# A change to a kernel

A Trainium2 kernel in raw Bass. Each change is traced through the code before it is run; then its result is given, and at the end why.

## The inputs

From the reference program:

~~~python
D_MODEL = 1024
BATCH = 1
SEQ = 512
DEPTH = 1
GRID_W = 64
CTX_LEN = 256
RET_HEADS = 4
RET_DK = 128
RET_DV = 128
RET_CHUNK = 128
GLA_HEADS = 4
GLA_DK = 64
GLA_DV = 128
GLA_RANK = 16
GLA_TAU = 16.0
GLA_CHUNK = 64
RET_WIDTH = RET_HEADS * RET_DV
GLA_WIDTH = GLA_HEADS * GLA_DV
D_MIX = RET_WIDTH + GLA_WIDTH
D_FF = 2816
N_MOD = 9
ROPE_BASE = 10000.0
EPS = 1e-6
IN_WIDTHS = (RET_HEADS * RET_DK, RET_HEADS * RET_DK, RET_WIDTH, RET_WIDTH,
             GLA_HEADS * GLA_DK, GLA_HEADS * GLA_DK, GLA_WIDTH, GLA_WIDTH, GLA_RANK, GLA_RANK)
IN_COLS = sum(IN_WIDTHS)
IN_SPLITS = tuple(int(v) for v in np.cumsum(IN_WIDTHS)[:-1])
N_ATTN_HEADS = 8
HEAD_DIM = 64
ATTN_WIDTH = N_ATTN_HEADS * HEAD_DIM
N_RG_BLOCKS = 8
RG_WIDTH = 512
RG_BLOCK = RG_WIDTH // N_RG_BLOCKS
MIX_WIDTH = ATTN_WIDTH + RG_WIDTH
IN_COLS_2 = 3 * ATTN_WIDTH + 2 * RG_WIDTH
DILATED_PATTERNS = ((128, 1), (512, 4), (2048, 16))
BAND_BLOCK = 64
ROPE_THETA = 10000.0
CONV_WIDTH = 4
RG_C = 8.0
def setup_inputs(seed=0):
    out = dict(first_inputs(seed))
    for name, value in second_inputs(seed + 1).items():
        if name != "x":
            out[name + "_2"] = value
    return out
def setup_inputs(seed=0):
    import zlib
    import numpy as np
    out = dict(_drawn_inputs(seed))
    spreads = {}
    factors = {'norm1_w': 5.843,
     'ret_norm_w': 6.61,
     'gla_norm_w': 6.976,
     'norm3_w': 6.271,
     'rg_a_b_2': 8.0,
     'rg_x_b_2': 8.0,
     'norm_cross_g_2': 8.0,
     'norm_mem_g_2': 6.988,
     'norm_mlp_g_2': 5.491}
    for name, (base, spread) in spreads.items():
        noise = np.random.default_rng([zlib.crc32(name.encode()), seed]).standard_normal(out[name].shape)
        drawn = base * np.exp(spread * noise) if base else spread * noise
        out[name] = jnp.asarray(drawn.astype(out[name].dtype))
    for name, factor in factors.items():
        out[name] = (out[name] * factor).astype(out[name].dtype)
    return out
~~~

## The kernel

This version passes the check below. Parts that the changes do not touch are left out, as marked.

~~~python
import math
from contextlib import ExitStack
import numpy as np
import concourse.bass as bass
from concourse import mybir
P = 128
D = 1024
KC = D // P
LAT, CTX = 512, 256
TOK = LAT + CTX
HALF = TOK // 2
DFF = 2816
# ... lines 13 to 16 left out
NMOD = 9
EPS = 1e-6
RING = 4
PANEL = KC * P
# ... lines 21 to 50 left out
P_CO = P_CQ + 4
P_MLP = P_CO + 4
N_PANELS = P_MLP + 2 * DFF2 // P
# ... lines 54 to 65 stand in the diff
WIN_ALONE = 18
WIN_CONTEXT = 16
FILL = (18, 19, 20, 21)
# ... lines 69 to 74 left out
DH = 64
# ... lines 76 to 82 left out
TILES = TOK // P
LT = LAT // P
HEADS = 4
LR_COLS = 48
LR_ROWS = 112
UW = 896
LEVELS = (1, 2, 4, 8, 16, 32, 64)
MASKED = len(LEVELS)
TOP = MASKED + 2
# ... lines 92 to 99 stand in the diff
    with ExitStack() as stack:
        KB = 1024
        origin = -(-nc.sbuf_base // 64) * 64
        def at(name, cols, offset, dt=f32, rows=P):
            return nc.alloc_sbuf_tensor_at(name, [rows, cols], dt, offset=origin + offset)
        R_RAW, R_HI, R_LO, R_XL, R_XC, R_H, R_G = 0, 16 * KB, 32 * KB, 48 * KB, 64 * KB, 72 * KB, 120 * KB
        R_TMP, R_ADA, R_VEC = 168 * KB, 180 * KB, 202 * KB
# ... lines 107 to 124 left out
        up_b = at("up_b", TOK, R_TMP)
        p7s = at("p7s", HALF, R_TMP + 6 * KB)
        s3 = at("s3", 512, R_TMP + 3 * KB)
        act_a = at("act_a", 2 * TOK, R_TMP)
        prod = at("prod", 2 * TOK, R_TMP + 6 * KB)
        ada_at = (R_MORE, R_H + 6 * KB, R_H + 30 * KB, R_G + 33 * KB, R_H + 15 * KB, R_H + 39 * KB, R_G, R_G + 8 * KB)
        ada_f = [at(f"ada_f{k}", KC * ADA_COLS, ada_at[k]) for k in range(KC)]
# ... lines 132 to 142 stand in the diff
        eps_t, zero_t, row_sel = eps_zero[:, 0:1], eps_zero[:, 1:2], eps_zero[:, 2:4]
        head_rms = at("head_rms", 2 * LT, R_VEC + 2336)
        rms = at("rms", LT + TILES, R_VEC + 5952)
        v_sum = at("v_sum", TILES * HEADS, R_VEC + 4992)
# ... lines 147 to 153 stand in the diff
        gg = at("gg", HEADS * LAT, R_G + 28 * KB)
        gf = at("gf", 2 * TOK, R_G + 36 * KB)
        gb = at("gb", 2 * TOK, R_G + 42 * KB)
        rv = at("rv", LT * 512, R_ADA)
        gv = at("gv", LT * 512, R_ADA + 8 * KB)
        gq = at("gq", 2 * LAT, R_ADA + 16 * KB)
# ... lines 160 to 186 left out
        s_gla = at("s_gla", 2 * TILES * LAT, R_G)
        ctx_k = [at(f"ctx_k{hp}", 2 * CTX, R_G + (12 + 12 * hp) * KB) for hp in range(2)]
        q_lv = at("q_lv", 2 * LAT, R_ADA)
        k_lv = at("k_lv", 2 * LAT, R_ADA + 4 * KB)
        d_lv = at("d_lv", 4 * LAT, R_H + 32 * KB)
        cum = at("cum", 4 * LAT, R_H + 40 * KB)
# ... lines 193 to 202 stand in the diff
        ru = at("ru", 4 * LAT, R_G + 24 * KB)
        ry = at("ry", 4 * LAT, R_G + 32 * KB)
        ck = at("ck", HEADS * CTX, R_G + 40 * KB)
        cv = at("cv", 2 * 512, R_G + 44 * KB)
        cs_in = at("cs_in", 2 * LAT, R_ADA)
        pos_i = at("pos_i", LAT, R_ADA + 4 * KB, i32)
        angle = at("angle", LAT, R_ADA + 6 * KB)
        turns = at("turns", LAT, R_ADA + 8 * KB)
        cs2 = at("cs2", 2 * LAT, R_TMP + 8 * KB)
        mem_sq = at("mem_sq", KC * CTX, R_ADA + 10 * KB)
        mem_sum = at("mem_sum", CTX, R_ADA + 18 * KB)
# ... lines 214 to 220 stand in the diff
        prob_b = at("prob_b", P_BUFS // 2 * LAT, R_XC)
        stat = at("stat", 3 * P_BUFS, R_ADA + 16 * KB)
        inv_diag = at("inv_diag", P_BUFS * P, R_ADA + 17 * KB)
        prob_t = [[at("prob_t00", LT * LAT, R_H + 32 * KB), at("prob_t01", LT * LAT, R_ADA)],
                  [at("prob_t10", LT * LAT, R_G + 24 * KB), at("prob_t11", LT * LAT, R_G + 32 * KB)]]
        uc = at("uc", 4 * LAT, R_ADA)
        rg_sb = at("rg_sb", 16 * P, R_ADA + 8 * KB)
# ... lines 228 to 232 left out
        ps = stack.enter_context(nc.psum_tensor("ps", [P, 8 * 512], f32))
        def bank(b, n=512, c0=0):
            return ps[:, b * 512 + c0:b * 512 + c0 + n]
        sems = {}
        def sem(name):
            sems[name] = stack.enter_context(nc.semaphore(name))
            return sems[name]
        raw_ready = [sem(f"raw_ready{s}") for s in range(RING)]
        hi_done, lo_done, panel_done = sem("hi_done"), sem("lo_done"), sem("panel_done")
        ada_ready = [sem(f"ada_ready{s}") for s in range(ADA_RING)]
# ... lines 243 to 249 stand in the diff
        condt_loaded, condt_ready, ada_mods = sem("condt_loaded"), sem("condt_ready"), sem("ada_mods")
        act_chain, dve_chain = sem("act_chain"), sem("dve_chain")
        mods_ready = sem("mods_ready")
        silu_done, up_evac, ghi_done, g_ready, down_evac = (sem(n) for n in ("silu_done", "up_evac", "ghi_done", "g_ready", "down_evac"))
        sq_ready, sum_done, stats_ready, root_ready, diag_ready, rstd_ready, xn_ready, hhi_done, h_ready = (
            sem(n) for n in ("sq_ready", "sum_done", "stats_ready", "root_ready", "diag_ready", "rstd_ready", "xn_ready", "hhi_done",
                             "h_ready"))
        out_done = sem("out_done")
        small_loaded = sem("small_loaded")
        mem_loaded, pos_loaded, win2_evac, cs_arg, cs_ready, rope2_done, bias_loaded, rg_loaded, cq_evac = (
            sem(n) for n in ("mem_loaded", "pos_loaded", "win2_evac", "cs_arg", "cs_ready", "rope2_done", "bias_loaded", "rg_loaded", "cq_evac"))
        a_scores, a_max, a_exp, a_prob, a_trans, a_copied, a_values = (
            sem(n) for n in ("a_scores", "a_max", "a_exp", "a_prob", "a_trans", "a_copied", "a_values"))
        rg_conv, rg_gates, rg_sig, rg_la, rg_exp, rg_v, rg_root, rg_hid = (
            sem(n) for n in ("rg_conv", "rg_gates", "rg_sig", "rg_la", "rg_exp", "rg_v", "rg_root", "rg_hid"))
        ls_exp, lsig_ready = sem("ls_exp"), sem("lsig_ready")
        lr_lo_done = sem("lr_lo_done")
        lr_split, lr_pe, lr_act, gate_act, gate_dve = (sem(n) for n in ("lr_split", "lr_pe", "lr_act", "gate_act", "gate_dve"))
        win_evac, rope_loaded, rope_done, u_loaded, masks_loaded = (
            sem(n) for n in ("win_evac", "rope_loaded", "rope_done", "u_loaded", "masks_loaded"))
        decay_made, exp_ready, s_ready, s_evac, pv_done = (sem(n) for n in ("decay_made", "exp_ready", "s_ready", "s_evac", "pv_done"))
        o_ready, o_copied, osq_ready, var_ready, oroot_ready, o_scaled, ohi_done, mix_ready = (
            sem(n) for n in ("o_ready", "o_copied", "osq_ready", "var_ready", "oroot_ready",
                             "o_scaled", "ohi_done", "mix_ready"))
        means_ready, rows_ready = sem("means_ready"), sem("rows_ready")
        mem_squared, mem_summed, mem_stats, mem_root, mem_inverse, mem_hi, mem_ready = (
            sem(n) for n in ("mem_squared", "mem_summed", "mem_stats", "mem_root", "mem_inverse", "mem_hi", "mem_ready"))
        lat_rows, gelu_done = sem("lat_rows"), sem("gelu_done")
        cum_ready, hdiag_ready, spread_ready = sem("cum_ready"), sem("hdiag_ready"), sem("spread_ready")
        rv_copied = sem("rv_copied")
        pair_rows = sem("pair_rows")
        last_ready = sem("last_ready")
        keys_ready = sem("keys_ready")
        h32_done, t_sums, t_rounded, t_ready, t4_rounded, t4_ready = (
            sem(n) for n in ("h32_done", "t_sums", "t_rounded", "t_ready", "t4_rounded", "t4_ready"))
        s_made, s_hi, s_lo, prod_done, seeded, x_silu, b_made, p1_made, g1_rounded, out_half = (
            sem(n) for n in ("s_made", "s_hi", "s_lo", "prod_done", "seeded", "x_silu", "b_made", "p1_made", "g1_rounded", "out_half"))
        qk_copied, v_centred = sem("qk_copied"), sem("v_centred")
        d_ready, x_ready, qk_ready, unit_ready, unit_dve, unit_act, ctx_arg, ctx_exp = (
            sem(n) for n in ("d_ready", "x_ready", "qk_ready", "unit_ready", "unit_dve", "unit_act", "ctx_arg", "ctx_exp"))
# ... lines 290 to 300 left out
        def apart_means():
            return ps[:, :].rearrange("p (t n) -> p t n", n=2 * 512)[:, :, 512:513].rearrange("p t o -> p (t o)")
# ... lines 303 to 312 left out
        def vcol(name, j=0, n=1):
            return vec[:, VEC_AT[name] + j:VEC_AT[name] + j + n]
# ... lines 315 to 334 left out
        norms = [Norm(0, TOK, (sc(0), sc(1)), (md(0, 0), md(1, 0))),
                 Norm(1, TOK, (sc(2), sc(3)), (md(0, 3), md(1, 3))),
                 Norm(2, LAT, (sc(4),), (md(0, 6),)),
                 Norm(3, LAT, (vc("final_norm_w"),), None, True),
                 Norm(4, LAT, (sc(0),), None),
                 Norm(5, LAT, (vc("norm_cross_g_2"),), None),
# ... lines 341 to 343 left out
        def hidden_groups():
            f, rows = 0, []
            f = FF
            for layer, (p0, T, sizes, gated) in ((1, (P_FFN2, LAT, FF_GROUPS, True)), (2, (P_MLP, LAT, (8,) * 4, False))):
                p, o = p0, L1_OUTS + (KC, 6 * KC)[layer - 1]
                for n, g in enumerate(sizes):
                    n_up = (2 if gated else 1) * g
                    rows.append(dict(layer=layer, n=n, T=T, g=g, gated=gated, p_up=p, p_down=p + n_up, f0=f, o0=o, last=n == len(sizes) - 1))
                    p += n_up + KC
                    f += g
                    o += KC
# ... lines 355 to 360 stand in the diff
            return L1_OUTS + {1: 0, 2: 1, 3: 4, 4: 4, 5: 5, 6: 6, 7: 10}[n] * KC
        def pair_group(m):
# ... lines 363 to 395 left out
        SELF = attention_items(8, aq, ak, av, DH, LAT, 0, 0, 12)
# ... lines 397 to 423 left out
            return 4 * ((u + 1) % 2) + 2 * a
        def scores_of(a):
# ... lines 426 to 431 stand in the diff
                h = slice(e * KC // 2 * CTX, (e + 1) * KC // 2 * CTX)
# ... lines 433 to 448 stand in the diff
                    sp.wait_ge(ada_used, ada_rows(k - ADA_RING + 1))
                sp.dma_start(ada_w[:, j * D:(j + 1) * D], ada_t[k]).then_inc(ada_ready[j], 16)
            def first_panel(p):
                s = p % RING
                if p >= RING:
                    sp.wait_ge(lo_done, p - RING + 1)
                    sp.dma_start(raw[:, s * PANEL:(s + 1) * PANEL], panels[p]).then_inc(raw_ready[s], 16)
# ... lines 456 to 459 left out
            first_panel(L1_DOWN[0])
            first_panel(L1_DOWN[0] + 1)
# ... lines 462 to 467 stand in the diff
                p0 = L1_DOWN[n] if kind == "d" else pair_panel(n)
                for p in range(p0, p0 + (4 if kind == "d" else 2)):
# ... lines 470 to 476 left out
            with sp.Fori(P_WIN // RING, N_PANELS // RING) as i:
                for s in range(RING):
                    sp.wait_ge(lo_done, (i - 1) * RING + s + 1)
                    sp.dma_start(raw[:, s * PANEL:(s + 1) * PANEL],
                                 panels[ds(i * RING + s, 1)].rearrange("a p n -> (a p) n")).then_inc(raw_ready[s], 16)
            for kc in range(KC):
                sp.wait_ge(xn_ready, norms[7].xn0 + kc + 1)
                sp.dma_start(out[0, :, kc * LAT:(kc + 1) * LAT], x_lat[:, kc * LAT:(kc + 1) * LAT]).then_inc(out_done, 16)
            sp.wait_ge(out_done, 16 * KC)
        @block.gpsimd
        def _(pool):
# ... lines 488 to 505 left out
            pool.memset(ones_k[:, :], 1.0 / D).then_inc(consts, 1)
            pool.memset(eps_t, EPS).then_inc(consts, 1)
# ... lines 508 to 546 left out
        def _(act):
            chain = [0]
            def link(ins):
                chain[0] += 1
                ins.then_inc(act_chain, 1)
                act.wait_ge(act_chain, chain[0])
            def round_panel(s, turn, p_done=None):
                act.wait_ge(raw_ready[s], turn * 16)
                if p_done is not None:
                    act.wait_ge(panel_done, done(p_done))
                sl = slice(s * PANEL, (s + 1) * PANEL)
                act.activation(whi[:, sl], raw[:, sl], ACT.Copy).then_inc(hi_done, 1)
            def round_ahead(p0, i, c):
                q = p0 + c + 2
                round_panel(q % RING, i + (q // RING + 1), i * RING + (q - RING))
            def square(m, kc):
                if m.n == 0:
# ... lines 564 to 572 stand in the diff
            def scaled_hi(m, kc):
                act.wait_ge(down_evac, x_final(m.n) + kc + 1)
                act.activation(split_of(m)[0][:, kc * LAT:(kc + 1) * LAT], x_lat[:, kc * LAT:(kc + 1) * LAT], ACT.Copy,
                               scale=m.A[0](kc)).then_inc(hhi_done, 1)
            def late_root(m):
                act.wait_ge(stats_ready, m.n + 1)
                act.activation(rms[:, 0:LT], bank(1, LT), ACT.Sqrt, bias=eps_t).then_inc(root_ready, 1)
            def square_both(kc):
                if kc >= 2:
                    act.wait_ge(sum_done, 3 * (KC - 1) + 2 * (kc - 1))
                x = x_lat[:, kc * LAT:(kc + 1) * LAT]
                plain, scaled = (act_a[:, 0:LAT], prod[:, TOK:TOK + LAT]) if kc == 0 else (a[:, 0:LAT] for a in squares)
                act.activation(plain, x, ACT.Square).then_inc(sq_ready, 1)
                act.activation(scaled, x, ACT.Square, scale=vcol("final_norm_w", kc)).then_inc(sq_ready, 1)
# ... lines 587 to 589 left out
            def memory_root():
                act.wait_ge(mem_stats, 1)
                act.activation(mem_rms[:, :], bank(7, 2), ACT.Sqrt, bias=eps_t).then_inc(mem_root, 1)
            def memory_hi():
                for kc in range(KC):
                    act.activation(h_hi[:, KC * LAT + kc * CTX:KC * LAT + (kc + 1) * CTX], x_ctx[:, kc * CTX:(kc + 1) * CTX], ACT.Copy,
                                   scale=vcol("norm_mem_g_2", kc)).then_inc(mem_hi, 1)
            def mix_root():
                act.wait_ge(means_ready, 1)
                act.activation(rms[:, 0:2 * LT], rms[:, 0:2 * LT], ACT.Sqrt).then_inc(root_ready, 2)
# ... lines 600 to 602 left out
            def norm_parts(m):
                act.wait_ge(stats_ready, m.n + 1)
                act.activation(rms[:, 0:TILES], bank(4, TILES), ACT.Sqrt, bias=eps_t).then_inc(root_ready, 1)
                for j, (_, n, c0, _) in enumerate(m.segs()):
# ... lines 607 to 611 left out
                    if j == 0:
                        round_panel((P_WIN + 3) % RING, (P_WIN + 3) // RING + 1, P_WIN - 1)
                        split_gates()
            def split_gates():
                act.wait_ge(small_loaded, 64)
                raw_parts = lr_raw[:, :].rearrange("p (k c) -> p k c", c=LR_COLS)
                act.activation(lr_parts[:, :, LR_COLS:64], raw_parts[:, :, 16:32], ACT.Copy)
# ... lines 619 to 631 stand in the diff
                    act.wait_ge(xn_ready, m.xn0 + kc + 1)
                    b = (kc % 2) * TOK
                    for j, (_, n, c0, _) in enumerate(m.segs()):
                        o = h_hi[:, m.at(kc, c0):m.at(kc, c0) + n]
                        if m.B is None:
                            ins = act.activation(o, prod[:, b + c0:b + c0 + n], ACT.Copy)
                        else:
# ... lines 639 to 652 stand in the diff
            def hidden_up(G):
                T, cols = G["T"], token_cols(G["T"])
                per_f = 2 if G["gated"] else 1
                f_per = RING // per_f
                def hidden(i, early=False):
                    for u in range(f_per):
                        if not (early and u == 0):
# ... lines 660 to 664 left out
                        if not G["gated"]:
                            act.wait_ge(up_evac, f + 3)
                            act.activation(prod[:, b:b + T], act_a[:, b:b + T], ACT.Square)
                            act.activation(g_hi[:, ds(fo, T)], act_a[:, b:b + T], ACT.Square).then_inc(ghi_done, 1)
# ... lines 669 to 675 left out
                        act.activation(g_hi[:, ds(fo, T)], prod[:, b:b + T], ACT.Copy).then_inc(ghi_done, 1)
                apart = G["n"] == 0 and G["layer"] == 2
# ... lines 678 to 681 left out
            def first_rounded(f):
                act.wait_ge(panel_done, done(2 * f))
                act.wait_ge(up_evac, f + 2)
                act.activation(columns_of(act_a, 0, TOK), outputs(4 * (f % 2), TOK), ACT.Silu).then_inc(silu_done, 1)
# ... lines 686 to 689 left out
                act.activation(g1_hi[:, f * TOK:(f + 1) * TOK], prod[:, 0:TOK], ACT.Copy).then_inc(ghi_done, 1)
# ... lines 691 to 798 left out
            def head_root(j):
                act.wait_ge(var_ready, j + 1)
                c = j % 2 * LT
                act.activation(head_rms[:, c:c + LT], bank(4, LT, c), ACT.Sqrt, bias=eps_t, scale=float(D // P)).then_inc(oroot_ready, 1)
# ... lines 803 to 820 left out
            def gate_unit(n):
# ... lines 822 to 826 left out
                for b in range(2):
                    ins = act.activation(y[:, b * HALF:(b + 1) * HALF], bank(1 + 4 * hp + 2 * b, HALF), ACT.Identity,
                                         bias=vcol(("gla_gate_b_f", "gla_gate_b_b")[d], hp))
# ... lines 830 to 947 left out
            def context_factors(hp):
# ... lines 949 to 954 left out
                act.activation(x[:, LAT:2 * LAT], suf[:, :], ACT.Exp).then_inc(x_ready, 1)
            def factors(hp, u):
# ... lines 957 to 960 left out
                act.activation(v[:, :, 1, :], v[:, :, 1, :], ACT.Exp).then_inc(x_ready, 1)
# ... lines 962 to 998 left out
            def pair_root(hp):
                act.wait_ge(var_ready, HEADS + hp + 1)
                act.activation(head_rms[:, :], bank(NORM_BANKS[0], 2 * LT), ACT.Sqrt, bias=eps_t, scale=float(D // P)).then_inc(oroot_ready, 1)
# ... lines 1002 to 1006 left out
            def input_projection2():
                act.wait_ge(mem_ready, 1)
                act.wait_ge(cs_arg, 1)
                act.dma_start(rg_sb[:, :], rg_w).then_inc(rg_loaded, 16)
                act.dma_start(bias_sb[:, :], window_bias).then_inc(bias_loaded, 16)
# ... lines 1012 to 1049 left out
            def rg_step(c, step):
# ... lines 1051 to 1060 left out
                elif step == 1:
                    act.wait_ge(rg_la, c + 1)
                    link(act.activation(rg_t[:, :], rg_r[:, :], ACT.Tanh))
                    act.activation(rg_r[:, :], rg_r[:, :], ACT.Exp, scale=-1.0).then_inc(rg_exp, 1)
                else:
                    act.wait_ge(rg_v, c + 1)
                    act.activation(rg_t[:, :], rg_t[:, :], ACT.Sqrt).then_inc(rg_root, 1)
# ... lines 1068 to 1072 left out
            def exponential(A, n):
# ... lines 1074 to 1081 left out
                act.activation(row, src, ACT.Exp, bias=stat[:, sl:sl + 1],
                               scale=-1.0 if A is SELF else r_cols[:, it:it + 1],
# ... lines 1084 to 1127 left out
            def cross_queries():
                for j in range(4):
                    q = P_CQ + j + 2
                    round_panel(q % RING, q // RING + 1, q - RING)
                    if j == 0:
# ... lines 1133 to 1155 stand in the diff
            first_layer()
            norm_parts(norms[1])
# ... lines 1158 to 1161 left out
            act.dma_start(x_ctx[:, :], mem_t).then_inc(mem_loaded, 16)
            act.dma_start(pos_i[:, :], positions.partition_broadcast(P)).then_inc(pos_loaded, 16)
# ... lines 1164 to 1196 left out
        def _(dve):
            chain = [0]
            def link(ins):
                chain[0] += 1
                ins.then_inc(dve_chain, 1)
                dve.wait_ge(dve_chain, chain[0])
            def ada_products(k, w, rows, rows_done):
                for r in range(rows):
                    dve.wait_ge(ada_used, rows_done + r)
                    dve.scalar_tensor_tensor(out=ada_prod[:, :], in0=w, scalar=1.0, in1=cond_b[:, r * D:(r + 1) * D], op0=ALU.mult,
                                             op1=ALU.mult, accum_out=mods[:, r * NMOD * KC + k:r * NMOD * KC + k + 1]).then_inc(ada_used, 1)
# ... lines 1208 to 1218 left out
            def add_squares(m, kc):
                if kc == KC - 1 and m.apart:
                    dve.sem_inc(sum_done, 1)
                    return
                dve.wait_ge(sq_ready, m.n * KC + kc + 1)
                if kc >= 2:
                    dve.wait_ge(sum_done, m.n * (KC - 1) + kc - 1)
                dve.tensor_tensor(act_a[:, 0:m.T], act_a[:, 0:m.T], squares[kc % 2][:, 0:m.T], ALU.add).then_inc(sum_done, 1)
            def add_both(kc):
                dve.wait_ge(sq_ready, 3 * KC + 2 * kc + 2)
                if kc >= 2:
                    dve.wait_ge(sum_done, 3 * (KC - 1) + 2 * (kc - 1))
                dve.tensor_tensor(act_a[:, 0:LAT], act_a[:, 0:LAT], squares[0][:, 0:LAT], ALU.add).then_inc(sum_done, 1)
                dve.tensor_tensor(prod[:, TOK:TOK + LAT], prod[:, TOK:TOK + LAT], squares[1][:, 0:LAT], ALU.add).then_inc(sum_done, 1)
            def token_factors(m):
                if m.n == 4:
                    dve.wait_ge(stats_ready, 5)
                    link(dve.tensor_scalar(rms[:, 0:LT], bank(5, LT), EPS, None, ALU.add))
                    dve.scalar_tensor_tensor(rms[:, LT:2 * LT], rms[:, 0:LT], EPS, bank(5, LT, LT), ALU.mult, ALU.add)\
                        .then_inc(means_ready, 1)
                    dve.wait_ge(root_ready, 5)
                    dve.reciprocal(rms[:, 0:2 * LT], rms[:, 0:2 * LT]).then_inc(diag_ready, 2)
                    return
                n = m.T // P
                dve.wait_ge(root_ready, m.n + 1)
                if m.n == 5:
                    link(dve.reciprocal(rms[:, 0:n], rms[:, 0:n]))
                    dve.tensor_scalar(r_cols[:, 0:LT], rms[:, 0:n], float(P) ** -0.5, None, ALU.mult)
                    link(dve.tensor_scalar(r_cols[:, LT:2 * LT], rms[:, 0:n], -float(P) ** -0.5, None, ALU.mult))
                    return
                dve.reciprocal(rms[:, 0:n], rms[:, 0:n]).then_inc(diag_ready, 1)
# ... lines 1250 to 1254 left out
            def norm_parts(m):
                token_factors(m)
                dve.wait_ge(rstd_ready, m.spreads + 1)
                for j, (xs, n, c0, _) in enumerate(m.segs()):
                    for kc in range(KC + 1):
# ... lines 1260 to 1263 left out
                        if kc > 0:
# ... lines 1265 to 1269 left out
                            dve.scalar_tensor_tensor(h_lo[:, sl], prod[:, b:b + n], m.B[j](k), h_hi[:, sl].bitcast(f32), ALU.add, ALU.subtract)\
# ... lines 1271 to 1274 left out
            def low_gates():
                dve.wait_ge(lr_split, 1)
# ... lines 1277 to 1289 stand in the diff
                        for j, (xs, n, c0, _) in enumerate(m.segs()):
                            o = xs[:, kc * n:(kc + 1) * n] if m.last else prod[:, b + c0:b + c0 + n]
# ... lines 1292 to 1309 left out
            def modulation(k):
                both = mods[:, :].rearrange("p (r m) -> p r m", r=2)
                bias = vcol("ada_b", 0, 2 * KC)[:, k:k + KC + 1:KC].rearrange("p (o q) -> p o q", o=1).broadcast_to([P, 2, 2])
                dve.wait_ge(ada_mods, k + 1)
                dve.tensor_tensor(both[:, :, k:k + KC + 1:KC], bank(5, 4, 4 * k).rearrange("p (q r) -> p r q", r=2), bias, ALU.add)\
                    .then_inc(mods_ready, 1)
                dve.wait_ge(mods_ready, k + 1)
                link(dve.scalar_tensor_tensor(scales[:, 0:2 * KC].rearrange("p (j c) -> p j c", j=2)[:, :, k], both[:, :, KC + k], 1.0,
                                              vcol("norm1_w", k).broadcast_to([P, 2]), ALU.add, ALU.mult))
# ... lines 1319 to 1333 left out
            def final_rows():
                dve.wait_ge(rstd_ready, 5)
                for kc in range(KC):
                    x = x_lat[:, kc * LAT:(kc + 1) * LAT]
                    dve.scalar_tensor_tensor(x, x, vcol("final_norm_w", kc), bank(3), ALU.mult, ALU.mult).then_inc(xn_ready, 1)
            def hidden_up(G):
                T, cols = G["T"], token_cols(G["T"])
                per_f = 2 if G["gated"] else 1
                f_per = RING // per_f
                with dve.Fori(0, G["g"] // f_per) as i:
                    for u in range(f_per):
# ... lines 1345 to 1350 left out
                        if G["gated"]:
                            dve.tensor_tensor(columns_of(prod, b, T), columns_of(act_a, b, T), outputs(4 * u + 2, T), ALU.mult).then_inc(up_evac, 1)
# ... lines 1353 to 1374 left out
            def first_output(f):
# ... lines 1376 to 1378 left out
                dve.tensor_tensor(columns_of(prod, 0, TOK), columns_of(act_a, 0, TOK), outputs(4 * (f % 2) + 2, TOK), ALU.mult).then_inc(up_evac, 1)
                dve.wait_ge(ghi_done, f + 1)
                sl = slice(f * TOK, (f + 1) * TOK)
                dve.tensor_tensor(g1_lo[:, sl], prod[:, 0:TOK], g1_hi[:, sl].bitcast(f32), ALU.subtract).then_inc(g_ready, 1)
# ... lines 1383 to 1431 left out
            def second_norm_vectors():
                dve.wait_ge(ada_used, ada_rows(NMOD * KC))
# ... lines 1434 to 1507 left out
            def hidden_down(G):
                T = G["T"]
# ... lines 1510 to 1838 left out
            def attention(A):
                if A is SELF:
                    dve.wait_ge(bias_loaded, 16)
                scale = float(A["dk"]) ** -0.5
                for n in range(A["n"] + 1):
# ... lines 1844 to 1859 left out
                    if n >= 1:
# ... lines 1861 to 1865 left out
                        if A is SELF:
                            dve.tensor_scalar(inv_diag[:, sl * P:(sl + 1) * P], ident[:, :], inv, None, ALU.mult).then_inc(a_prob, 1)
# ... lines 1868 to 1888 left out
                link(dve.tensor_scalar(o, u_in, w[2], vcol("conv_b_2", c), ALU.mult, ALU.add))
# ... lines 1890 to 1919 left out
                dve.tensor_tensor(o_lo[:, sl], ru[:, c * LAT:(c + 1) * LAT], o_hi[:, sl].bitcast(f32), ALU.subtract).then_inc(mix_ready, 1)
            dve.sem_inc(up_evac, 2)
# ... lines 1922 to 1935 stand in the diff
            input_projection()
            retention()
# ... lines 1938 to 1978 left out
        def _(pe):
# ... lines 1980 to 2009 left out
            def late_stats(m):
                pe.wait_ge(sum_done, (m.n + 1) * (KC - 1))
                if m.n == 4:
# ... lines 2013 to 2015 left out
                    ins.then_inc(stats_ready, 2)
# ... lines 2017 to 2019 left out
                ins.then_inc(stats_ready, 1)
# ... lines 2021 to 2040 left out
            def spread(out, c):
                return pe.transpose(out, rms[:, c:c + 1].broadcast_to([P, P]), ident[:, :])
# ... lines 2043 to 2049 stand in the diff
                    for t in range(LT):
                        ins = pe.matmul(bank(2 * t + 1, 1), squares[(KC - 1) % 2][:, t * P:(t + 1) * P], ones_k[:, 0:1],
                                        start=False, stop=True)
                ins.then_inc(stats_ready, 1)
# ... lines 2054 to 2061 left out
            def modulation_rows(k):
                pe.wait_ge(ada_loaded[k], 16)
                for kc in range(KC):
                    j = kc % 4
                    ins = pe.matmul(ps[32 * j:32 * j + 32, 4 * 512 + k % 2 * ADA_COLS:4 * 512 + (k % 2 + 1) * ADA_COLS], cond_w[:, kc * 32:(kc + 1) * 32],
                                    ada_f[k][:, kc * ADA_COLS:(kc + 1) * ADA_COLS], start=kc < 4, stop=kc >= 4)
                ins.then_inc(ada_rows_done, 1)
            def modulation_columns(k):
                pe.wait_ge(ada_copied, k + 1)
                if k:
                    pe.wait_ge(mods_ready, k)
# ... lines 2073 to 2092 stand in the diff
                        pe.wait_ge(h_ready, kc + 1)
                        w = slice(c * PANEL + kc * P, c * PANEL + (kc + 1) * P)
                        for j, (wt, a) in enumerate(((whi, h_hi), (whi, h_lo), (wlo, h_hi))):
                            for b, c0, n in halves(TOK):
                                ins = pe.matmul(bank(2 * c + b, n), wt[:, w], a[:, hidden_at(kc, c0):hidden_at(kc, c0) + n],
# ... lines 2098 to 2105 stand in the diff
                    if part:
                        pe.wait_ge(lo_done, s + 1)
# ... lines 2108 to 2279 left out
            def project(n, b0, last_use):
                kind, first, n_p = WIN[n]
                T = TOK if kind in ("rk", "gk") else LAT
# ... lines 2283 to 2640 left out
def shape_tables():
# ... lines 2642 to 2645 left out
    for p, d in enumerate(rotary_order(2, 32)):
        pos = (tok // 64) if d < 64 else (tok % 64)
        angle[p] = pos * np.float32(freqs[d % 32])
        sign[p] = -1.0 if d % 64 < 32 else 1.0
    rope_grid = np.concatenate([np.cos(angle), sign * np.sin(angle)], axis=1)
    p = np.arange(P)[:, None]
    u_tab = np.arange(UW)[None, :] - 384 - p
    i = np.arange(P)[None, :]
# ... lines 2654 to 2660 stand in the diff
    pp = np.array([[inv_freq[d % 32], -1.0 if d < 32 else 1.0] for d in order], np.float32)
    i, j = np.arange(LAT)[:, None], np.arange(LAT)[None, :]
    times = sum(((i - j) % dil == 0) & (abs(i - j) <= window // 2) for window, dil in ((128, 1), (512, 4), (2048, 16)))
    bias = np.where(times > 0, np.log(np.maximum(times, 1)) * DH ** 0.5, -1e30)
    bias = bias.reshape(LT, P, LAT).transpose(1, 0, 2).reshape(P, LT * LAT)
    return {"rope_pp_h": pp, "window_bias": bias.astype(np.float32)}
def kernel(**inputs):
# ... lines 2668 to 2671 left out
    def columns(a):
        return a.reshape(-1, P).T
    a = {k: np.asarray(v) for k, v in inputs.items()}
    vecs = np.zeros((P, N_VEC), np.float32)
# ... lines 2676 to 2680 left out
    panels = np.zeros((N_PANELS, P, PANEL), np.float32)
    at = [0]
# ... lines 2683 to 2757 left out
    rg_w = np.zeros((P, 2, 2, 4, P), np.float32)
    for z in range(2):
        for g, name in enumerate(("rg_a_w_2", "rg_x_w_2")):
            for n in range(8):
                r = slice(64 * (n % 2), 64 * (n % 2) + 64)
                rg_w[r, z, g, n // 2, r] = a[name][0, z, n]
    cond = np.concatenate([a["c"][0], a["c_ctx"]])
    lr_w, gate_w = np.zeros((P, KC, LR_COLS), np.float32), np.zeros((LR_ROWS, 512), np.float32)
    for d, name in enumerate(("gla_gate_w_f", "gla_gate_w_b")):
        lr_w[:, :, 32 * d:32 * d + 16] = w[:, 3584 + 16 * d:3600 + 16 * d].reshape(KC, P, 16).transpose(1, 0, 2)
        for r in (32 * d, 64 + 32 * d):
# ... lines 2769 to 2787 stand in the diff
        "rg_w": rg_w.reshape(P, 16 * P),
    }
    nc = bacc.Bacc("TRN2", target_bir_lowering=False, num_devices=1, dynamic_dma_scratch_size=1024)
    args = [nc.dram_tensor(n, v.shape, mybir.dt.from_np(v.dtype), kind="ExternalInput").ap() for n, v in arrays.items()]
    out = nc.dram_tensor("out", (1, P, KC * LAT), mybir.dt.float32, kind="ExternalOutput").ap()
    build(nc, *args, out)
# ... lines 2794 to 2796 left out
~~~

## The check

Each version is built for the chip and then run in the instruction-level simulator with its race detector on. The run must end, and the outputs must be finite and agree with the reference within bounds. A version can fail by a data race, a semaphore race, a deadlock, NaN or inf, wrong values, a read of memory that it has not written, or a refusal by the build. The simulator fills memory that was never written with NaN and refuses most reads of bytes that still belong to an earlier tile.

## Change 1, to the kernel above

~~~diff
--- before.py
+++ after.py
@@ -54,12 +54,13 @@
 assert all(p % RING == 0 for p in (P_WIN, P_WOUT, P_FFN2, P_WIN2, P_WOUT2, P_CQ, P_CO, P_MLP, N_PANELS))
 VEC_WIDTHS = dict(norm1_w=8, norm2_w=8, norm3_w=8, final_norm_w=8, norm_mix_g_2=8, norm_cross_g_2=8, norm_mem_g_2=8,
                   norm_mlp_g_2=8, norm_final_g_2=8, ada_b=72, ret_norm_w=4, gla_norm_w=4, gla_gate_b_f=2,
-                  gla_gate_b_b=2, conv_b_2=4, conv_w_2=16, rg_a_b_2=8, rg_x_b_2=8, rg_lambda_2=8)
+                  gla_gate_b_b=2, conv_b_2=4, conv_w_2=16, rg_a_b_2=8, rg_x_b_2=8)
 VEC_AT, _n = {}, 0
 for _k, _w in VEC_WIDTHS.items():
     VEC_AT[_k] = _n
     _n += _w
 N_VEC = _n
+N_EARLY = N_VEC + 16 + 128 + 16
 WIN = [("rq", 0, 1), ("rq", 1, 1), ("rq", 2, 1), ("rq", 3, 1), ("rg", 4, 1), ("rg", 5, 1), ("rg", 6, 1), ("rg", 7, 1),
        ("rk", 8, 1), ("rk", 9, 1), ("rk", 10, 1), ("rk", 11, 1), ("rv", 12, 4), ("gv", 16, 4), ("gk", 20, 1), ("gk", 21, 1),
        ("gq", 22, 1), ("gq", 23, 1), ("gg", 24, 1), ("gg", 25, 1), ("gg", 26, 1), ("gg", 27, 1)]
@@ -92,8 +93,8 @@
 UNITS = TOP + 2
 assert 2 ** TOP == LAT
 SWAP16 = [(i + 16) % 32 for i in range(32)]
-def build(nc, x_t, ctx_t, cond, ada_t, vecs, panels, lr_w, gate_w, decays, rope_grid, u_tab, level_masks, diag2, ident_h,
-          ada_p, cond_t, mem_t, positions, rope_pp_h, window_bias, rg_w, out):
+def build(nc, x_t, ctx_t, cond, ada_t, early_h, panels, lr_w, gate_w, rope_grid, u_tab, level_masks, diag2,
+          ada_p, mem_t, positions, rope_pp_h, window_bias, rg_w, out):
     f32, f32r, bf16, i32 = mybir.dt.float32, mybir.dt.float32r, mybir.dt.bfloat16, mybir.dt.int32
     ACT, ALU, AX = mybir.ActivationFunctionType, mybir.AluOpType, mybir.AxisListType
     ds = bass.ds
@@ -132,11 +133,12 @@
         ada_row = [at(f"ada_row{b}", ADA_COLS, R_G + (16 + b) * KB) for b in range(2)]
         ada_w = at("ada_w", ADA_RING * D, R_ADA)
         cond_b = at("cond_b", 2 * D, R_ADA + 12 * KB)
-        cond_s = at("cond_s", 2 * KC, R_ADA + 21 * KB)
         cond_w = at("cond_w", 32 * KC, R_ADA + 20 * KB)
         ada_prod = at("ada_prod", D, R_ADA + 20 * KB, bf16)
-        vec = at("vec", N_VEC, R_VEC)
-        mods = at("mods", 2 * NMOD * KC, R_VEC + 800)
+        early = at("early", N_EARLY, R_VEC)
+        vec, lsig = early[:, 0:N_VEC], early[:, N_VEC:N_VEC + 16]
+        ident, cond_s = early[:, N_VEC + 16:N_VEC + 16 + P], early[:, N_VEC + 16 + P:N_EARLY]
+        mods = at("mods", 2 * NMOD * KC, R_VEC + 5120)
         scales = at("scales", 5 * KC, R_VEC + 1408)
         gates = at("gates", 4 * KC, R_VEC + 1664)
         eps_zero = at("eps_zero", 4, R_VEC + 1792)
@@ -147,7 +149,6 @@
         ones_k = at("ones_k", P, R_VEC + 1824)
         lr_raw = at("lr_raw", KC * LR_COLS, R_VEC + 2368)
         gate_sb = [at("gate_sb_f", 256, R_VEC + 3904, rows=LR_ROWS), at("gate_sb_b", 256, R_MORE + 13824, rows=LR_ROWS)]
-        ident = at("ident", P, R_VEC + 5440)
         rq = at("rq", HEADS * LAT, R_G)
         rk = at("rk", HEADS * TOK, R_G + 8 * KB)
         rg = at("rg", HEADS * LAT, R_G + 20 * KB)
@@ -193,10 +194,9 @@
         suf = at("suf", LAT, R_TMP + 8 * KB)
         masks = at("masks", 7 * P, R_XC, i32)
         diag2_sb = at("diag2_sb", P, R_XC + 3584)
-        lsig = at("lsig", 16, R_VEC + 1568)
         nlsig_both = at("nlsig_both", 8, R_VEC + 1632)
         nlsig, lsig_ctx = nlsig_both[:, 0:4], nlsig_both[:, 4:8]
-        ls_tmp = at("ls_tmp", 4 * 16, R_TMP + 11 * KB + 512)
+        ls_tmp = at("ls_tmp", 4 * 16, R_ADA + 21 * KB)
         aq = at("aq", 4 * LAT, R_G)
         ak = at("ak", 4 * LAT, R_G + 8 * KB)
         av = at("av", LT * 512, R_G + 16 * KB)
@@ -214,7 +214,7 @@
         mem_rms = at("mem_rms", 2, R_VEC + 5088)
         r_mem = at("r_mem", CTX, R_ADA + 21 * KB)
         r_lat = at("r_lat", LAT, R_TMP + 4 * KB)
-        rope_decay = at("rope_decay", 6, R_VEC + 1376)
+        rope_decay = at("rope_decay", 6, R_VEC + 1568)
         rope_pp, nlsig_ctx = rope_decay[:, 0:2], rope_decay[:, 2:6]
         bias_sb = at("bias_sb", LT * LAT, R_MORE)
         prob_a = at("prob_a", P_BUFS // 2 * LAT, R_ADA + 8 * KB)
@@ -243,7 +243,7 @@
         ada_used = sem("ada_used")
         x_loaded = [sem("x_loaded0"), sem("x_loaded1")]
         vec_loaded, cond_loaded, consts = sem("vec_loaded"), sem("cond_loaded"), sem("consts")
-        first_loaded, sel_ready = sem("first_loaded"), sem("sel_ready")
+        sel_ready = sem("sel_ready")
         cond_ready = sem("cond_ready")
         ada_loaded = [sem(f"ada_loaded{kc}") for kc in range(KC)]
         ada_rows_done, ada_copied = sem("ada_rows_done"), sem("ada_copied")
@@ -355,6 +355,7 @@
             return rows
         GROUPS = hidden_groups()
         squares = [prod[:, 0:TOK], act_a[:, TOK:2 * TOK]]
+        first_squares = [a[:, b * TOK:(b + 1) * TOK] for a in (act_a, prod) for b in range(2)]
         def ada_rows(k):
             return 2 * min(k, ADA_BOTH) + max(k - ADA_BOTH, 0)
         def x_final(n):
@@ -426,6 +427,7 @@
             return s_gla[:, a * TILES * LAT:(a + 1) * TILES * LAT].rearrange("p (j i) -> p j i", j=TILES)
         @block.sync
         def _(sp):
+            sp.dma_start(early[:, :], early_h).then_inc(vec_loaded, 16)
             for e in range(2):
                 h = slice(e * KC // 2 * LAT, (e + 1) * KC // 2 * LAT)
                 sp.dma_start(x_lat[:, h], x_t[:, h]).then_inc(x_loaded[e], 16)
@@ -433,16 +435,12 @@
                 sp.dma_start(x_ctx[:, h], ctx_t[:, h]).then_inc(x_loaded[e], 16)
             for k in range(KC):
                 sp.dma_start(ada_f[k][:, :], ada_p[k]).then_inc(ada_loaded[k], 16)
-                if k == 1:
+                if k == 0:
                     for s in range(2):
                         sp.dma_start(raw[:, s * PANEL:(s + 1) * PANEL], panels[s]).then_inc(raw_ready[s], 16)
             for s in range(2, RING):
                 sp.dma_start(raw[:, s * PANEL:(s + 1) * PANEL], panels[s]).then_inc(raw_ready[s], 16)
             sp.dma_start(cond_b[:, :], cond.partition_broadcast(P)).then_inc(cond_loaded, 16)
-            sp.dma_start(lr_raw[:, :], lr_w).then_inc(small_loaded, 16)
-            for d in range(2):
-                sp.dma_start(gate_sb[d][:, :], gate_w[:, d * 256:(d + 1) * 256]).then_inc(small_loaded, 16)
-            sp.dma_start(rope_pp[:, :], rope_pp_h).then_inc(small_loaded, 16)
             def ada_load(k):
                 j = (k - ADA_PE) % ADA_RING
                 if k >= ADA_PE + ADA_RING:
@@ -462,6 +460,10 @@
             ada_load(ADA_PE + 7)
             first_panel(L1_DOWN[0] + 2)
             first_panel(L1_DOWN[0] + 3)
+            sp.dma_start(lr_raw[:, :], lr_w).then_inc(small_loaded, 16)
+            for d in range(2):
+                sp.dma_start(gate_sb[d][:, :], gate_w[:, d * 256:(d + 1) * 256]).then_inc(small_loaded, 16)
+            sp.dma_start(rope_pp[:, :], rope_pp_h).then_inc(small_loaded, 16)
             late = []
             for st in STAGES[L1_SIZES[0] + 1:]:
                 kind, n = st
@@ -564,9 +566,11 @@
                     act.wait_ge(x_loaded[kc // (KC // 2)], 32)
                 else:
                     act.wait_ge(down_evac, x_final(m.n) + kc + 1)
-                if kc >= 3:
+                if m.n == 0 and kc >= 4:
+                    act.wait_ge(sum_done, kc - 3)
+                elif m.n and kc >= 3:
                     act.wait_ge(sum_done, m.n * (KC - 1) + kc - 2)
-                buf = act_a[:, 0:TOK] if kc == 0 else squares[kc % 2]
+                buf = first_squares[kc % 4] if m.n == 0 else act_a[:, 0:TOK] if kc == 0 else squares[kc % 2]
                 for xs, n, c0, _ in m.segs():
                     ins = act.activation(buf[:, c0:c0 + n], xs[:, kc * n:(kc + 1) * n], ACT.Square)
                 ins.then_inc(sq_ready, 1)
@@ -619,13 +623,16 @@
                 act.activation(lr_parts[:, :, 0:LR_COLS], raw_parts, ACT.Copy).then_inc(lr_split, 1)
             def norm(m):
                 act.wait_ge(stats_ready, m.n + 1)
-                means = apart_means() if m.apart else bank(5, m.T // P, 64)
-                act.activation(rms[:, 0:m.T // P], means, ACT.Sqrt, bias=eps_t).then_inc(root_ready, 1)
                 if m.n == 0:
+                    act.activation(rms[:, 0:4], ps[:, 0:4 * 512].rearrange("p (t n) -> p t n", n=512)[:, :, 0], ACT.Sqrt, bias=eps_t)
+                    act.activation(rms[:, 4:TILES], ps[:, 6 * 512:8 * 512].rearrange("p (t n) -> p t n", n=512)[:, :, 0], ACT.Sqrt, bias=eps_t)\
+                        .then_inc(root_ready, 1)
                     modulation_row(0)
+                    round_panel(1, 1)
                     modulation_row(1)
-                    round_panel(0, 1)
-                    round_panel(1, 1)
+                else:
+                    means = apart_means() if m.apart else bank(5, m.T // P, 64)
+                    act.activation(rms[:, 0:m.T // P], means, ACT.Sqrt, bias=eps_t).then_inc(root_ready, 1)
                 if m.last:
                     return
                 for kc in range(KC):
@@ -639,14 +646,13 @@
                             ins = act.activation(o, prod[:, b + c0:b + c0 + n], ACT.Identity, bias=m.B[j](kc))
                     ins.then_inc(hhi_done, 1)
                     if m.n == 0:
+                        if kc + 2 < KC:
+                            modulation_row(kc + 2)
                         for j, (_, n, c0, _) in enumerate(m.segs()):
                             ins = act.activation(h32[kc][:, c0:c0 + n], prod[:, b + c0:b + c0 + n], ACT.Identity, bias=m.B[j](kc))
                         ins.then_inc(h32_done, 1)
-                    if m.n == 0 and kc + 2 < KC:
-                        modulation_row(kc + 2)
-                if m.n == 0:
-                    round_panel(2, 1)
-                    round_panel(3, 1)
+                    if m.n == 0 and kc in (KC - 3, KC - 2):
+                        round_panel(kc - 3, 1)
             def modulation_row(k):
                 act.wait_ge(ada_rows_done, k + 1)
                 act.activation(ada_row[k % 2][:, :], bank(4, ADA_COLS, k % 2 * ADA_COLS), ACT.Copy).then_inc(ada_copied, 1)
@@ -1133,23 +1139,16 @@
                         late_root(norms[5])
                     act.wait_ge(panel_done, done(P_CQ + j))
                     act.activation(aq[:, j * LAT:(j + 1) * LAT], bank(2 * j), ACT.Copy).then_inc(cq_evac, 1)
-            act.dma_start(cond_s[:, :], cond_t).then_inc(condt_loaded, 16)
-            act.dma_start(vec[:, :], vecs).then_inc(vec_loaded, 16)
-            act.dma_start(lsig[:, 0:8], decays.partition_broadcast(P)).then_inc(first_loaded, 16)
-            act.dma_start(ident[:, :], ident_h).then_inc(first_loaded, 16)
-            act.preload_act_table_set("exp_and_others")
             act.wait_ge(vec_loaded, 16)
-            act.wait_ge(first_loaded, 32)
-            link(act.activation(lsig[:, 8:16], vcol("rg_lambda_2", 0, 8), ACT.Copy))
-            link(act.activation(ls_tmp[:, 0:16], lsig[:, :], ACT.Abs))
-            act.activation(ls_tmp[:, 0:16], ls_tmp[:, 0:16], ACT.Exp, scale=-1.0).then_inc(ls_exp, 1)
-            act.wait_ge(condt_loaded, 16)
             act.wait_ge(consts, 4)
             act.activation(cond_w[:, :].rearrange("p (k c) -> p k c", c=32)[:, :, 0:2], cond_s[:, :].rearrange("p (k r) -> p k r", r=2),
                            ACT.Silu).then_inc(condt_ready, 1)
+            link(act.activation(ls_tmp[:, 0:16], lsig[:, :], ACT.Abs))
+            act.activation(ls_tmp[:, 0:16], ls_tmp[:, 0:16], ACT.Exp, scale=-1.0).then_inc(ls_exp, 1)
             act.preload_act_table_set("sqrt_and_others")
             for kc in range(KC):
                 square(norms[0], kc)
+            round_panel(0, 1)
             norm(norms[0])
             act.wait_ge(cond_loaded, 16)
             act.activation(cond_b[:, :], cond_b[:, :], ACT.Silu).then_inc(cond_ready, 1)
@@ -1277,13 +1276,14 @@
                 raw_parts = lr_raw[:, :].rearrange("p (k c) -> p k c", c=LR_COLS)
                 dve.tensor_tensor(lr_parts[:, :, 64:LR_ROWS], raw_parts, lr_parts[:, :, 0:LR_COLS].bitcast(f32), ALU.subtract).then_inc(lr_lo_done, 1)
             def norm(m):
-                if m.n:
-                    token_factors(m)
+                token_factors(m)
+                if m.n == 0:
+                    modulation(0)
                 dve.wait_ge(rstd_ready, m.spreads + 1)
                 for kc in range(KC + 1):
                     if kc < KC:
                         b = (kc % 2) * TOK
-                        if m.n == 0:
+                        if m.n == 0 and kc:
                             modulation(kc)
                         if m.n == 0 and kc >= 2:
                             dve.wait_ge(h32_done, kc - 1)
@@ -1922,14 +1922,10 @@
             dve.sem_inc(g_ready, 2)
             dve.sem_inc(down_evac, KC)
             dve.wait_ge(vec_loaded, 16)
-            dve.wait_ge(first_loaded, 32)
             dve.tensor_reduce(out=row_sel, in_=ident[:, :].rearrange("p (j c) -> p c j", c=32)[:, 0:2, :], axis=AX.X, op=ALU.add)\
                 .then_inc(sel_ready, 1)
             log_sigmoids()
             dve.sem_inc(ada_used, 2 * ADA_PE)
-            for kc in range(1, KC):
-                add_squares(norms[0], kc)
-            token_factors(norms[0])
             norm(norms[0])
             first_layer()
             norm_parts(norms[1])
@@ -2043,7 +2039,7 @@
             def norm_means(m):
                 pe.wait_ge(sum_done, (m.n + 1) * (KC - 1))
                 for t in range(m.T // P):
-                    out = bank(2 * t + 1, 1) if m.apart else bank(5, 1, 64 + t) if m.n == 0 else bank(4, 1, t)
+                    out = bank(2 * t + 1, 1) if m.apart else bank(4, 1, t)
                     ins = pe.matmul(out, act_a[:, t * P:(t + 1) * P], ones_k[:, 0:1], start=True, stop=not m.apart)
                 if m.apart:
                     pe.wait_ge(sq_ready, (m.n + 1) * KC)
@@ -2073,20 +2069,31 @@
                 for q in range(2):
                     ins = pe.matmul(bank(5, 2, 4 * k + 2 * q), ada_row[k % 2][:, q * P:(q + 1) * P], row_sel, start=True, stop=True)
                 ins.then_inc(ada_mods, 1)
+            def first_sums(kc):
+                pe.wait_ge(sq_ready, kc + 1)
+                for t in range(TILES):
+                    ins = pe.matmul(bank(t if t < 4 else t + 2, 1), first_squares[kc % 4][:, t * P:(t + 1) * P], ones_k[:, 0:1],
+                                    start=kc == 0, stop=kc == KC - 1)
+                ins.then_inc(stats_ready if kc == KC - 1 else sum_done, 1)
             def head():
                 pe.wait_ge(consts, 4)
+                for kc in range(KC // 2):
+                    first_sums(kc)
                 pe.wait_ge(condt_ready, 1)
                 modulation_rows(0)
-                norm_means(norms[0])
-                pe.wait_ge(first_loaded, 32)
+                for kc in range(KC // 2, KC):
+                    first_sums(kc)
                 norm_spread(norms[0])
                 pe.wait_ge(sel_ready, 1)
                 modulation_columns(0)
                 modulation_rows(1)
                 modulation_columns(1)
+                modulation_rows(2)
                 for kc in range(KC):
                     if kc + 2 < KC:
-                        modulation_rows(kc + 2)
+                        modulation_columns(kc + 2)
+                    if kc and kc + 3 < KC:
+                        modulation_rows(kc + 3)
                     for c in range(2):
                         if kc == 0:
                             pe.wait_ge(lo_done, c + 1)
@@ -2098,8 +2105,8 @@
                                                 start=kc == 0 and j == 0, stop=kc == KC - 1 and j == 2)
                         if kc == KC - 1:
                             ins.then_inc(panel_done, 1)
-                        if c == 0 and kc + 2 < KC:
-                            modulation_columns(kc + 2)
+                    if kc == 0:
+                        modulation_rows(3)
             def rounded_first(s, cols, at_):
                 pe.wait_ge(hi_done, s + 1)
                 for part, (wt, acts) in enumerate(((whi, (h_hi, h_lo)), (wlo, (h_hi,)))):
@@ -2654,7 +2661,7 @@
     level_masks = np.concatenate([((p // (2 * h) == i // (2 * h)) & (p // h != i // h)) for h in LEVELS], axis=1)
     return {"rope_grid": rope_grid.astype(np.float32), "u_tab": u_tab.astype(np.float32),
             "level_masks": level_masks.astype(np.int32), "diag2": (2.0 * np.eye(P)).astype(np.float32),
-            "ident": np.eye(P, dtype=np.float32)}
+            }
 def window_tables():
     inv_freq = np.float32(10000.0) ** (-np.arange(32, dtype=np.float32) / np.float32(32))
     order = rotary_order(1, 32) * 2
@@ -2769,19 +2776,20 @@
             gate_w[r:r + 16, 256 * d:256 * d + 256] = a[name][0]
     ada_p = a["ada_w"][0][:, :ADA_PE * P].reshape(KC, P, 2, KC, P).transpose(3, 1, 0, 2, 4)
     ada_p = np.ascontiguousarray(ada_p).reshape(KC, P, KC * ADA_COLS)
+    decays = np.concatenate([a["ret_decay_f"][0], a["ret_decay_b"][0]])
+    early = np.concatenate([vecs, np.broadcast_to(decays, (P, 8)), columns(a["rg_lambda_2"]), np.eye(P, dtype=np.float32),
+                            cond.reshape(2, KC, P).transpose(2, 1, 0).reshape(P, 2 * KC)], axis=1).astype(np.float32)
     arrays = {
         "x_t": feature_major(a["x"][0]),
         "ctx_t": feature_major(a["ctx"][0]),
         "cond": cond,
         "ada_t": np.ascontiguousarray(a["ada_w"][0].T.reshape(NMOD * KC, P, D)),
-        "vecs": vecs,
+        "early_h": early,
         "panels": panels,
         "lr_w": lr_w.reshape(P, KC * LR_COLS),
         "gate_w": gate_w,
-        "decays": np.concatenate([a["ret_decay_f"][0], a["ret_decay_b"][0]]),
         **shape_tables(),
         "ada_p": ada_p,
-        "cond_t": np.ascontiguousarray(cond.reshape(2, KC, P).transpose(2, 1, 0).reshape(P, 2 * KC)),
         "mem_t": feature_major(a["mem_2"][0]),
         "positions": np.ascontiguousarray(a["positions_2"][0]),
         **window_tables(),
~~~

### Trace

1. Hunks in order.
- `VEC_WIDTHS` drops `rg_lambda_2`; `N_EARLY` is new.
- `build` takes `early_h` in place of `vecs`, `decays`, `ident_h` and `cond_t`.
- `early` holds `vec`, `lsig`, `ident` and `cond_s`. `mods` moves to R_VEC+5120, `rope_decay` to +1568, `ls_tmp` to R_ADA+21 KB.
- `first_loaded` is gone; `first_squares` has four buffers.
- SP loads `early` first, panels 0 and 1 after `ada_f[0]`, and `small_loaded` transfers later.
- ACT: `square`, `norm` and the prologue change order and waits.
- DVE: norm 0 `add_squares` is removed and `modulation(0)` is moved.
- PE: `first_sums` uses banks 0-3, 6 and 7; `head` is reordered.
- Host tables build `early`.

2. Space. The remaining widths are 9·8 + 72 + 4+4+2+2+4+16+8+8 = 192. `N_EARLY` = 192+16+128+16 = 352 columns = 1408 bytes, ending exactly where `scales` starts. `scales` ends at 1568. `rope_decay` takes 1568-1592, below `nlsig_both` at 1632. `mods` is 144 columns = 576 bytes, 5120-5696, above `mem_rms` (5088-5096) and below `rms` at 5952. Left-out declarations might use 5120-5440; no printed line shows one.

3. Does `ls_tmp` hit live data? It takes 256 bytes at R_ADA+21 KB. `cond_w` ends at 21 KB and `cond_b` at 20 KB. The bf16 `ada_prod` spans 20-22 KB and overlaps. DVE runs `log_sigmoids()` before `norm(norms[0])`, while the products also need the later silu of `cond_b`. ACT's writes precede `ls_exp`. The old place lay inside `prod[:, TOK:]`, which is now a square buffer, so the move separates them.

4. Does host order match? Columns are vecs, 8 decays, 8 lambda, eye, then cond as (p, k, r). The slices are `lsig` 192:208, `ident` 208:336, `cond_s` 336:352. Lambda is 8 columns, as its former width says. The `arrays` order matches the `build` argument order name by name. The filling of `vecs` is left out.

5. Who orders `ident` and `cond_s` now? ACT and DVE wait `vec_loaded, 16`. PE lost `first_loaded`, but waits `condt_ready, 1`, incremented by ACT after its own `vec_loaded` wait, before `norm_spread` uses `ident`. `ones_k` is covered by `consts, 4`. `condt_loaded` loses its increment, and its only printed wait goes too.

6. Square ring. kc=0..3 fill the two halves of `act_a` and the two of `prod` with no wait on `sum_done`. kc=4 waits `sum_done` 1, which is `first_sums(0)`, the reader of buffer 0. kc=5 waits 2; kc=7 waits 4, reader of buffer 3. PE's `modulation_rows(0)` sits between, needing `condt_ready` (already given) and a DMA. No cycle exists there.

7. Counts. `first_sums` gives `sum_done` 7 increments (kc 0..6), then `stats_ready` 1. Seven is KC-1, so norm 1's base `m.n * (KC - 1)` holds. Do PE and DVE increments of one semaphore race? DVE's first comes in norm 1, long after `stats_ready` → `root_ready` → DVE, and PE's last `sum_done` precedes `stats_ready`. They are ordered.

8. PSUM sums. Six groups use six different banks, each with `start` only at kc=0. The Trainium skill's PSUM page says a first matmul clears bits for its whole bank on the written quadrants; here no two groups share a bank, and `modulation_rows(0)` writes bank 4. Sums therefore survive. ACT reads column 0 of banks 0-3 into rms 0:4 and of banks 6-7 into rms 4:6, matching `t if t < 4 else t + 2`. The increment is on the second read; ScalarE is strict FIFO, and both reads precede `root_ready` in it. DVE then makes `diag_ready`. The body of `norm_spread` is left out; its transposes read the reciprocals in `rms`, so the `diag_ready` wait must be there. Matmuls into banks 0-3 come later, after `h_ready`.

9. Are `prod` halves free when DVE writes normalised rows? Their last readers are `first_sums(6)` and `(7)`, the latter giving `stats_ready`; DVE is behind `root_ready`. Free.

10. Modulation, first trips. PE: rows(0), spread, columns(0) (waits `ada_copied` 1), rows(1), columns(1) (`ada_copied` 2, `mods_ready` 1), rows(2). DVE runs `token_factors` first, giving the spread its input, then `modulation(0)`, which waits `ada_mods` 1 from columns(0). ACT rounds panel 1 between rows 0 and 1, needing only its DMA. These progress.

11. Loop kc=0: PE columns(2) needs `ada_copied` 3 and `mods_ready` 2. ACT copies row 2 after hi(0), from rows(2) already issued; DVE gives `mods_ready` 2 at kc=1. The matmuls need `h_ready` 1 and `lo_done` 2, whose panels 0 and 1 ACT rounded already. Then rows(3). At ACT kc=1, row 3 is wanted before h32(1): PE needs lo(0), which DVE does after xn(1), needing `hhi_done` 1 only. xn(1) has no `h32_done` wait. Closed without a cycle.

12. Middle trip, ACT kc=4: row 6 needs rows(6), at PE kc=3 behind columns(5): `ada_copied` 6 came at ACT kc=3, and `mods_ready` 5 from DVE before xn(4). Prior matmuls need `h_ready` 3, lo(2), done in DVE's trip 3. DVE trip 5 waits `h32_done` 4, h32(3), behind row 5, which is reached. Last: PE kc=4 issues rows(7), kc=5 columns(7); DVE kc=7 needs `ada_mods` 8. ACT rounds panels 2 and 3 at kc=5 and 6, keeping `hi_done` order 0,1,2,3.

13. Bank 4 conflict? Every rows(k) follows columns(k-1), which waited `ada_copied` k, so ACT's read of the previous row is complete. Bank 5: columns(k) waits `mods_ready` k, DVE's read of k-1. `ada_row[k % 2]` is rewritten only after `ada_rows_done` k+1, behind columns(k-2).

14. Does a later row load meet overwritten `ada_f`? If `h_hi` starts at R_H with 3 KB per kc, `ada_f1` at +6 KB meets hi(2) and `ada_f4` at +15 KB meets hi(5). ACT took row 1 before the loop and row 4 in trip 2. hi still follows row kc+1 as it did, and h32(kc) now follows row kc+2 rather than kc+1, so it is strictly later.

15. Small loads. They sit behind `first_panel(L1_DOWN[0] + 3)`, whose `lo_done` wait concerns the first layer. ACT's printed wait for 64 is in `norm_parts(norms[1])`, after `first_layer()`. Four transfers still give 64, and SP does not need the gates to get there.

16. Forecast: no fault follows from the printed lines. The riskiest new access is reuse of `prod` and banks 0-3, 6, 7 after the sums, closed by `stats_ready` on `first_sums(7)` and the `root_ready` chain. Residual risk lies in the unseen declarations near R_VEC+5120, in hidden uses of removed names and in `norm_spread`. The version is expected to pass.

Verdict before the run: it passes the check (chance of passing: 84 in 100).

### Result

The version passed the check.

## Why change 1 passed

A near version failed with a data race:

~~~text
PsumBankConflict: PSUM bank conflict (core 0): Activation READ(ps) and the earlier PE WRITE(ps) both use PSUM bank 4, partitions 0-31, and nothing orders them: the earlier instruction is PE instruction #109 and engine Activation is only synchronized with PE instructions through #104.
Prior Instruction I-7553 :  PE Matmult out=[dt.float32@ps_set+2048:[[4096, 32], [1, 256]]] in=[dt.float32@ada_f4_91_set+1024:[[2048, 128], [1, 256]], dt.float32@cond_w_99_set+128:[[256, 128], [1, 32]]] start_tensor_calc=False stop_tensor_calc=True tile_size=(128, 32) tile_position=(0, 0) 
[cut]
~~~

From that version to this one:

~~~diff
--- before.py
+++ after.py
@@ -2091,8 +2091,8 @@
                 modulation_rows(2)
                 for kc in range(KC):
+                    if kc + 2 < KC:
+                        modulation_columns(kc + 2)
                     if kc and kc + 3 < KC:
                         modulation_rows(kc + 3)
-                    if kc + 2 < KC:
-                        modulation_columns(kc + 2)
                     for c in range(2):
                         if kc == 0:
~~~

The tightest spot is PSUM bank 4. `modulation_rows(k)` writes one half of it and ACT copies that half out with `bank(4, ADA_COLS, k % 2 * ADA_COLS)`, so row k-1's copy can meet row k's matmuls in one bank at different columns. `modulation_rows` has no wait on ACT's copies. Its protection is its place in PE order: `modulation_columns(k - 1)` comes first and executes `pe.wait_ge(ada_copied, k)`. In this version every rows(k) for k from 1 to 7 follows columns(k-1).

The near version put `modulation_rows(kc + 3)` ahead of `modulation_columns(kc + 2)`. At kc=1, rows(4) then ran after only `ada_copied` 3, so row 3's copy could still be reading. The message names a PE write from `ada_f4`, output offset 2048 (bank 4, first half), against an Activation read of bank 4, partitions 0-31. The read's columns are cut, but copies 0 to 2 were already waited for, so it is very likely row 3's, in the other half.

The deciding rule is on the Trainium skill's PSUM page: two engines must be ordered per bank and 32-partition quadrant, whatever the address. The message agrees. The near order was not run on a chip, and this simulator pass shows nothing about one.

The trace in hindsight. The forecast was right. Step 13 decided it: "Every rows(k) follows columns(k-1), which waited ada_copied k" is exactly the order that the near version broke, first at rows(4). Recounted, the 192 and 352 columns, the 1408 and 5696 byte ends, the seven `sum_done` increments and the trips of steps 10 to 12 agree with the code. Steps 2, 8 and 14 leaned on left-out lines: other declarations near R_VEC+5120, the body of `norm_spread`, and an assumed `h_hi` layout of 3 KB per kc. The pass leaves none of them as a failure that the check catches; step 15's unseen waits for the early panels did not hang either.

To carry over. When matmul groups that alternate between halves of one PSUM bank are reordered, check that the wait for the other engine's copy of the previous half still precedes the next group on the PE queue, since separate columns do not separate the bank.
